# A change to a kernel

A Trainium2 kernel in Tile. Each change is traced through the code before it is run; then its result is given, and at the end why.

## The inputs

From the reference program:

~~~python
D_MODEL = 1024
BATCH = 1
SEQ = 1024
DEPTH = 2
HEAD_DIM = 64
N_MIXERS = 2
A_Q_HEADS = 16
A_KV_HEADS = 4
A_HALF_WINDOW = 128
B_GROUPS = ((128, 1), (512, 4), (2048, 16))
B_Q_HEADS = 8
B_KV_HEADS = 2
D_FF = -(-8 * D_MODEL // (3 * 256)) * 256
A_QKV = (A_Q_HEADS + 2 * A_KV_HEADS) * HEAD_DIM
B_QKV = len(B_GROUPS) * (B_Q_HEADS + 2 * B_KV_HEADS) * HEAD_DIM
A_OUT = A_Q_HEADS * HEAD_DIM
B_OUT = B_Q_HEADS * HEAD_DIM
N_A_LAYERS = (DEPTH + 1) // 2
N_B_LAYERS = DEPTH // 2
RMS_EPS = 1e-6
NEG = -1e30
kernel_name = "hybrid_window_dilated_alibi_encoder"
_drawn_inputs = setup_inputs
def setup_inputs(seed: int = 0) -> dict:
    key = jax.random.key(seed)
    ks = jax.random.split(key, 16)
    D = D_MODEL
    nrm = lambda k, shape, scale: jax.random.normal(k, shape, jnp.float32) * scale
    return {
        "x": nrm(ks[0], (BATCH, SEQ, D), 1.0),
        "c": nrm(ks[1], (BATCH, D), 1.0),
        "ada_w": nrm(ks[2], (DEPTH, D, 6 * D), 0.5 * D ** -0.5),
        "ada_b": nrm(ks[3], (DEPTH, 6 * D), 0.1),
        "norm_mix": 1.0 + nrm(ks[4], (DEPTH, D), 0.05),
        "norm_ffn": 1.0 + nrm(ks[5], (DEPTH, D), 0.05),
        "ffn_w_in": nrm(ks[6], (DEPTH, D, 2 * D_FF), D ** -0.5),
        "ffn_w_out": nrm(ks[7], (DEPTH, D_FF, D), D_FF ** -0.5),
        "a_w_in": nrm(ks[8], (N_A_LAYERS, D, A_QKV), D ** -0.5),
        "a_w_out": nrm(ks[9], (N_A_LAYERS, A_OUT, D), A_OUT ** -0.5),
        "a_sink": nrm(ks[10], (N_A_LAYERS, A_Q_HEADS), 0.5),
        "b_w_in": nrm(ks[11], (N_B_LAYERS, D, B_QKV), D ** -0.5),
        "b_w_out": nrm(ks[12], (N_B_LAYERS, B_OUT, D), B_OUT ** -0.5),
        "final_norm": 1.0 + nrm(ks[13], (D,), 0.05),
    }
def setup_inputs(seed=0):
    import zlib
    import numpy as np
    out = dict(_drawn_inputs(seed))
    spreads = {}
    factors = {'norm_mix': 5.23, 'a_sink': 64.0}
    for name, (base, spread) in spreads.items():
        noise = np.random.default_rng([zlib.crc32(name.encode()), seed]).standard_normal(out[name].shape)
        drawn = base * np.exp(spread * noise) if base else spread * noise
        out[name] = jnp.asarray(drawn.astype(out[name].dtype))
    for name, factor in factors.items():
        out[name] = (out[name] * factor).astype(out[name].dtype)
    return out
~~~

## The kernel

This version passes the check below. Parts that the changes do not touch are left out, as marked.

~~~python
from collections import deque
from contextlib import ExitStack
import concourse.bass as bass
import concourse.tile as tile
from concourse import mybir
F = mybir.dt.float32
R = mybir.dt.float32r
I32 = mybir.dt.int32
AF = mybir.ActivationFunctionType
ALU = mybir.AluOpType
AX = mybir.AxisListType
P = 128
D = 1024
KT = D // P
T = 1024
HT = 512
NF = 22
# ... lines 18 to 25 left out
V_NM, V_NF, V_FN, V_C, V_AB = 0, 16, 32, 40, 48
V_W = 144
N_FIRST = 6
# ... lines 29 to 31 left out
PRE_BUFS = 4, 1
PRE = (2,) * 14
PRE_LAG = 4
N_DVE = 5
A_BUFS = 2
RAW1 = 3
FILL_A = ((0, 1), (2, 1), (3, 6), (4.5, 6), (19, 62), (31, 120), (31.5, 121), (32, 136))
FILL_B = ((0, 38), (4, 47), (8, 56), (17, 76), (19, 81), (20, 98), (20.5, 98), (22, 100), (33, 143), (38, 158), (41.5, 192), (60, 214))
# ... lines 40 to 49 stand in the diff
WAITS = (0, 2, 2, 1)
FIRST_D = tuple((d, 1) for d in range(8))
N_MAX = max(n for _, n in FIRST_D)
def f32(ap):
    return ap.bitcast(F)
def halves(t):
    return slice(t * HT, (t + 1) * HT)
def head_rows(par):
    return slice(64 * par, 64 * par + 64), slice(64 - 64 * par, 128 - 64 * par)
def run(steps):
    for _ in steps:
        pass
class Trunk:
# ... lines 63 to 69 stand in the diff
        return self.tc.tile_pool(name=name, bufs=1, reuse_waits="tile")
    def psum(self, name):
        return self.tc.tile_pool(name=name, bufs=1, space=bass.MemoryType.PSUM, reuse_waits="tile")
    def setup(self):
        nc, ctx, a = self.nc, self.ctx, self.a
        self.const = ctx.enter_context(self.sb("const"))
        self.main = ctx.enter_context(self.sb("main"))
        self.psn = ctx.enter_context(self.psum("psn"))
        self.banks = deque([(self.psn, "d", 2)])
        self.wslots = deque([(self.main, 2)])
        self.norm_bank = self.bank
# ... lines 81 to 83 left out
        self.vec = c.tile([P, V_W], F, name="vec")
        self.ones = c.tile([P, P], F, name="ones")
        self.cond = c.tile([P, KT], F, name="cond")
        self.mod = c.tile([P, 2, 48], F, name="mod")
# ... lines 88 to 90 left out
        nc.sync.dma_start(self.vec, a["vec"])
        nc.vector.memset(self.ones, 1.0)
        nc.scalar.activation(self.cond, self.vec[:, V_C:V_C + KT], AF.Silu)
    def setup_late(self):
# ... lines 95 to 97 left out
        nc.gpsimd.tensor_scalar(self.sink[:, 1], self.sink[:, 0], -1.0, None, op0=ALU.mult)
    def ada_columns(self, layer, acc, tr, pool, cols):
        nc = self.nc
        n = acc.shape[1] // P
        nc.vector.transpose(tr, acc)
        red = pool.tile([P, 4 * n], F, name="ada_r", tag="ada_r", bufs=2)
        nc.vector.tensor_reduce(red, tr.rearrange("p (b j) -> p b j", j=32), axis=AX.X, op=ALU.add)
        yield
        ps = self.norm_bank()
        rv = red.rearrange("p (j b) -> p b j", b=4)
        for b in range(4):
            nc.tensor.matmul(ps[32 * b:32 * b + 32, 0:n], lhsT=self.cst[:, C_SEL:C_SEL + 32], rhs=rv[:, b], start=True, stop=True)
        bias = self.vec[:, V_AB + 48 * layer:V_AB + 48 * layer + 48]
        nc.vector.tensor_tensor(self.mod[:, layer, cols], ps[:, 0:n], bias[:, cols], op=ALU.add)
    def ada_gain(self, layer, j, k0, k1):
# ... lines 113 to 126 stand in the diff
                else:
                    nc.vector.scalar_tensor_tensor(acc, w, s, acc, op0=ALU.mult, op1=ALU.add)
# ... lines 129 to 153 stand in the diff
    def load_w(self, src, w):
        pool, n = self.raw[0]
        self.raw.rotate(1)
        raw = pool.tile([P, D], F, name="raw", tag="raw", bufs=n)
        self.nc.sync.dma_start(raw, src)
        self.split_w(w, raw)
        return w
    def fetch(self):
        key = self.plan.popleft()
        src = self.a[key[0]][key[1:]]
        pool, n = self.wslots[0]
        self.wslots.rotate(-1)
        self.ready.append((key, self.load_w(src, pool.tile([P, 2, D], R, name="w", tag="w", bufs=n))))
    def weight(self, *key):
        while len(self.ready) < len(self.wslots) and self.plan:
            self.fetch()
        got, w = self.ready.popleft()
# ... lines 171 to 177 stand in the diff
            nc.scalar.activation(ssq, x, AF.Square)
        else:
            tag, n = self.sq
            sq = pool.tile([P, HT], F, name="sq", tag=tag, bufs=n)
            nc.scalar.activation(sq, x, AF.Square)
            self.summed = nc.vector.tensor_tensor(ssq, ssq, sq, op=ALU.add).ins
    def rms(self, ssq, eng=None):
        nc = self.nc
        ps = self.norm_bank()
        for j in range(4):
            mm = nc.tensor.matmul(ps[:, j:j + 1], lhsT=ssq[:, j * P:(j + 1) * P], rhs=self.ones[:, 0:1], start=True, stop=True)
        self.norm_mm = [mm.ins]
        st = self.main.tile([P, 3, 4], F, name="st", tag="nst", bufs=2)
        v, y, t = st[:, 0], st[:, 1], st[:, 2]
        nc.scalar.activation(v, ps[:, 0:4], AF.Copy, bias=EPS, scale=1.0 / D)
        e = eng or nc.gpsimd
        e.tensor_scalar(y.bitcast(I32), v.bitcast(I32), -0.5, float(0x5F3759DF), op0=ALU.mult, op1=ALU.add)
        for _ in range(3):
            e.tensor_tensor(t, y, y, op=ALU.mult)
            if eng is nc.vector:
                e.scalar_tensor_tensor(t, t, -0.5, v, op0=ALU.mult, op1=ALU.mult)
                self.newton = e.scalar_tensor_tensor(y, t, 1.5, y, op0=ALU.add, op1=ALU.mult).ins
            else:
                e.tensor_tensor(t, t, v, op=ALU.mult)
                e.tensor_scalar(t, t, -0.5, 1.5, op0=ALU.mult, op1=ALU.add)
                e.tensor_tensor(y, y, t, op=ALU.mult)
        rb = self.norm_bank()
# ... lines 205 to 208 left out
    def htile(self, shape, dtype=R):
        return self.main.tile([P] + shape, dtype, name="h", tag="h", bufs=8)
    def modulate(self, x, k, rb, layer, j, pool, h, low="v"):
# ... lines 212 to 223 left out
        for _ in range(KT // 2):
# ... lines 225 to 227 left out
    def norm_half(self, xs, ssq, layer, j, pool, eng=None, lows="v" * KT):
# ... lines 229 to 233 left out
    def acc3(self, ps, w, x, first, last):
        mm = self.nc.tensor.matmul
        mm(ps, lhsT=w[0], rhs=x[0], start=first, stop=False)
        mm(ps, lhsT=w[0], rhs=x[1], start=False, stop=False)
        mm(ps, lhsT=w[1], rhs=x[0], start=False, stop=last)
    def project_steps(self, ps, w, h, n=KT):
# ... lines 240 to 244 left out
    def project(self, ps, w, h):
        run(self.project_steps(ps, w, h))
# ... lines 247 to 252 left out
    def weave(self, unit, first, second):
        got = None
        gens = deque(g for g in (second, first) if g is not None)
        n = 0
        while gens:
# ... lines 258 to 261 left out
            except StopIteration as e:
                if g is first:
                    got = e.value
# ... lines 265 to 267 left out
        return got
# ... lines 269 to 277 left out
    def fill_step(self):
        self.made += 1
        with ExitStack() as es:
            if len(self.marks) > self.look:
                es.enter_context(self.tc.issue_after(self.marks[-1 - self.look]))
# ... lines 283 to 285 left out
                self.fill.popleft()
    def project_rows(self, ps, w, h, c):
        ws = [(v[:, 0, k], v[:, 1, k]) for v in w for k in range(v.shape[2])]
        for k in range(KT):
# ... lines 290 to 312 stand in the diff
        return pool.tile([P, HT], F, name="ps_d", tag=tag, bufs=n)
# ... lines 314 to 333 stand in the diff
            pss[gu, t] = self.bank()
        pair = [self.project_steps(pss[gu, t], ws[gu], h) for gu in range(2)]
        for _ in range(KT):
            for p in pair:
                next(p, None)
            yield
# ... lines 340 to 397 stand in the diff
        tiles = [att.tile([P, per, width], F, name="p", tag="p", bufs=np) for _ in range(4 // per)]
        pt = [p[:, g] for p in tiles for g in range(per)]
        for p in tiles if zero else ():
            nc.gpsimd.memset(p[:, :, zero], 0.0)
        for g in range(4):
# ... lines 403 to 405 left out
            self.marks.append(mm.ins)
            nc.vector.tensor_tensor_reduce(pt[g][:, lo:hi], ps[:, lo:hi], bias[g][:, lo:hi], -1.0,
                                           -NEG if sink is None else sink[1][:, g:g + 1],
                                           op0=ALU.add, op1=ALU.min, accum_out=n[:, g:g + 1])
            yield
        if sink is not None:
            st = att.tile([P, 2, 4], F, name="st", tag="st", bufs=6)
            e, r = st[:, 0], st[:, 1]
            nc.vector.tensor_tensor(e, sink[0], n, op=ALU.add)
# ... lines 415 to 419 left out
        nc.vector.tensor_tensor(l, l, e, op=ALU.add)
        nc.vector.reciprocal(r, l)
        for g in range(4):
            if g < 3:
                nc.vector.tensor_scalar(pt[g][:, lo:hi], pt[g][:, lo:hi], r[:, g:g + 1], None, op0=ALU.mult)
# ... lines 425 to 427 left out
    def weigh(self, psp, att, pt, chunks, out, low, par):
# ... lines 429 to 431 left out
        todo = []
# ... lines 433 to 448 left out
        for _ in range(WAITS[len(chunks)]):
# ... lines 450 to 457 left out
    def stack_q(self, ps, par, out, view=lambda ap: ap):
# ... lines 459 to 462 left out
    def bias_tiles(self, pool, dist, slopes, bufs, eng=None):
        bs = []
        for s in slopes:
            b = pool.tile([P, 384], F, name="bias", tag="bias", bufs=bufs)
            (eng or self.nc.gpsimd).tensor_scalar(b[:, 0:dist.shape[1]], dist, -s, None, op0=ALU.mult)
            bs.append(b)
        return bs
    def out_spill(self, t, d, ps, layer, x_src, x_dst, ssq, pool):
        nc = self.nc
        x = pool.tile([P, HT], F, name="xst", tag="t2", bufs=self.t2)
        nc.sync.dma_start(x, x_src[d, :, halves(t)])
        self.residual(x, ps, layer, 2, d)
        nc.sync.dma_start(x_dst[d], x)
        self.square(x, d, ssq, pool)
        got = self.att.tile([P, HT], F, name="xm", tag="q", bufs=16)
        nc.sync.dma_start(got, x_dst[d])
        return got
    def start(self):
# ... lines 481 to 483 left out
        self.kh = [att.tile([P, T], R, name=f"kh{i}") for i in range(4)]
        self.kl = [att.tile([P, T], R, name=f"kl{i}") for i in range(4)]
        self.vt = att.tile([P, 8, 4, P], R, name="vt")
        self.q = {}
        self.plan.extend(("a_w_q", 1, g) for g in range(4) if 6 + g >= N_FIRST)
        self.plan.extend(("a_w_k", j) for j in range(2))
        self.plan.extend(("a_w_q", p, g) for p in range(2) for g in range(4))
# ... lines 491 to 498 stand in the diff
        self.raw2 = self.raw2_es.enter_context(self.sb("raw2"))
        with self.sb("start") as st, self.sb("first") as sf, self.psum("ps_start") as psp:
            xs = [[], []]
            ssq1 = st.tile([P, HT], F, name="ssq1")
            def load_x(t, i):
                xs[t].append(self.htile([4, HT], F) if (t, i) == (1, 0) else st.tile([P, 4, HT], F, name="xs", tag="xs", bufs=2))
                for k in range(0, 4, 2):
                    nc.sync.dma_start(xs[t][i][:, k:k + 2], a["x"][4 * i + k:4 * i + k + 2, :, halves(t)].rearrange("k p q -> p k q"))
            def tiles(t):
                return [xs[t][k // 4][:, k % 4] for k in range(KT)]
            self.norm_bank = lambda: psp.tile([P, HT], F, name="ps_n", tag="n")
# ... lines 510 to 512 left out
            ssq = self.new_ssq(sf)
            for k in range(KT):
                self.square(tiles(0)[k], k, ssq, st)
            rb = self.rms(ssq, nc.vector)
            pss = [self.bank() for _ in range(2)] + [psp.tile([P, HT], F, name=f"ps{i}") for i in range(N_FIRST - 2)]
            h = [self.new_h()]
            wss, raws = [], []
            def load_ada(d0, n):
                ws = []
                for i in range(n):
                    w = self.htile([2 * D], F)
                    nc.sync.dma_start(w, a[f"ada_w0_{d0}"][:, 2 * i * D:2 * (i + 1) * D])
                    ws += [w[:, c:c + 2 * P * n] for c in range(0, 2 * D, 2 * P * n)]
                wss.append(ws)
                for d in range(d0, d0 + n):
                    raw = sf.tile([P, N_FIRST * P], F, name="raw1", tag="raw1", bufs=RAW1)
# ... lines 529 to 532 left out
            for ci, (d0, n) in enumerate(FIRST_D):
# ... lines 534 to 538 left out
                acc, acc2, pr = (sf.tile([P, 2 * P * N_MAX], F, name="acc0", tag=tag, bufs=A_BUFS)[:, 0:2 * P * n] for tag in ("acc0", "acc1", "acc2"))
# ... lines 540 to 565 left out
            for i in range(2):
                self.q_out_a(0, i, 0, pss[i])
            for j in range(2):
                self.k_out_a(j, 0, pss[2 + j])
            for i in range(4, N_FIRST):
                self.q_out_a((i - 2) // 4, (i - 2) % 4, 0, pss[i])
            self.raw = deque([(self.main, 1), (self.raw2, 1)])
            with self.tc.issue_after(self.loaded):
                for _ in range(2):
                    self.fetch()
                load_x(1, 1)
            for k in range(KT):
                self.square(tiles(1)[k], k, ssq1, st)
            h.append(self.norm_half(tiles(1), ssq1, 0, 0, st, lows=LOWS["start"]))
        return h
    def k_out_a(self, j, t, ps):
        nc = self.nc
        for par in range(2):
            own, other = head_rows(par)
            hd = self.kh[2 * j + par]
            nc.scalar.activation(hd[own, halves(t)], ps[own], AF.Copy)
            nc.scalar.activation(hd[other, halves(t)], ps[own], AF.Copy)
            low = self.kl[2 * j + par]
            self.evac = nc.vector.tensor_tensor(low[own, halves(t)], ps[own], f32(hd[own, halves(t)]), op=ALU.subtract).ins
            nc.gpsimd.tensor_copy(low[other, halves(t)], f32(low[own, halves(t)]))
    def q_out_a(self, p, g, t, ps):
        for par in range(2):
            o = self.att.tile([P, HT], R, name="q", tag="q", bufs=16)
            self.stack_q(ps, par, o)
# ... lines 595 to 601 stand in the diff
        self.banks = deque([(self.psn, "d", 2)])
        self.wslots = deque([(self.main, 2)])
        self.norm_bank = self.bank
        kh, kl, vt, q = self.kh, self.kl, self.vt, self.q
        x_mid = self.dram.tile([KT, P, HT], F, name="x_mid_a")
        def k_tile(j, t):
            ps = self.bank()
            self.project(ps, self.weight("a_w_k", j), h[t])
            self.k_out_a(j, t, ps)
        def v_tile(w, tb):
            ps = self.bank()[:, 0:256]
            self.project_rows(ps, w, h[tb // 4], slice((tb % 4) * P, (tb % 4) * P + P))
            pv = ps.rearrange("p (h d) -> p h d", d=64)
            nc.scalar.activation(vt[:, tb, :, 0:64], pv, AF.Copy)
            self.evac = nc.vector.tensor_tensor(vt[:, tb, :, 64:128], pv, f32(vt[:, tb, :, 0:64]), op=ALU.subtract).ins
        def q_tile(p, g, t):
            ps = self.bank()
            yield from self.project_steps(ps, self.weight("a_w_q", p, g), h[t])
            self.q_out_a(p, g, t, ps)
        with self.raw2_es, sb("pre_w") as prew, sb("pre") as pre:
            self.norm_bank = lambda: psp.tile([P, HT], F, name="ps_n", tag="o", bufs=2)
            self.banks += [(psp, tag, 2) for tag in BANKS_A]
            bg = self.ada_steps(0, (2, 3, 4), pre, *PRE_BUFS)
            self.ada_pe = PRE_PE
            w = prew.tile([P, 3, KT, 256], R, name="wv")[:, 0:2]
            todo = deque(PRE)
            done = []
            def step():
                done.append(self.evac)
                with ExitStack() as s:
                    if len(done) > PRE_LAG:
                        s.enter_context(self.tc.issue_after(done[-1 - PRE_LAG]))
                    for _ in range(todo.popleft()):
                        next(bg, None)
# ... lines 636 to 652 left out
        self.banks = deque([(self.psn, "d", 2)])
        self.norm_bank = self.bank
        wp, wk = (es.enter_context(sb(n)) for n in ("probs_a", "work_a"))
        self.raw = deque([(self.main, 1)])
# ... lines 657 to 680 left out
        def out_0(d):
            ps = self.bank()
            yield from out_proj(ps, d, oTs[0])
            if d == 0:
                spill["ssq"] = self.new_ssq(wk)
                spill["x"] = []
            spill["x"].append(self.out_spill(0, d, ps, layer, x_src, x_mid, spill["ssq"], wk))
            if d == KT - 1:
                spill["h"] = self.norm_half(spill["x"], spill["ssq"], layer, 1, wk)
# ... lines 690 to 692 left out
        pend = deque()
        for i, (t, hd, b) in enumerate(units):
            if i % 16 == 0:
                oTs.append([[self.htile([4, HT]) for _ in range(2)] for _ in range(2)])
# ... lines 697 to 703 left out
            pend.append((hd, b, pt, oTs[t]))
        while self.fill:
            self.fill_step()
        while pend:
# ... lines 708 to 714 stand in the diff
            nc.sync.dma_start(self.xs[0][k], x_mid[k])
        self.ffn_more()
        ssq = self.new_ssq(self.pool)
        for d in range(KT):
            ps = self.bank()
            run(out_proj(ps, d, oTs[1]))
            x = self.xs[1][d]
            nc.sync.dma_start(x, x_src[d, :, halves(1)])
# ... lines 723 to 732 stand in the diff
            self.plan.extend(("b_w_q", 2, g) for g in range(4))
        self.plan.extend([("b_w_k", 1)] * 2 + [("b_w_q", 1, g) for g in range(4)])
# ... lines 735 to 743 stand in the diff
        dram = self.dram
        vd = dram.tile([T, 3, 2, P], F, name="vd")
        qd = dram.tile([3, 4, 2, P, T], F, name="qd")
        od = [None, dram.tile([P, 4, T], F, name="od1"), dram.tile([P, 4, 2, HT], F, name="od2")]
        sd = [[dram.tile([2, 64, 64], F, name=f"sd{t}_{i}") for i in range(3)] for t in range(2)]
        ad = [[dram.tile([8, HT], F, name=f"ad{t}_{i}") for i in range(3)] for t in range(2)]
        es = ExitStack()
        psp = es.enter_context(self.psum("psb"))
        self.banks = deque([(self.psn, "d", 2)])
        self.wslots = deque([(self.main, 2)])
        self.norm_bank = self.bank
        kp = es.enter_context(sb("att_b"))
        self.raw = deque([(self.main, 1), (kp, 1)])
# ... lines 757 to 767 left out
        def part(gi, t, ap):
            if gi == 0:
                return ap[:, halves(t)]
# ... lines 771 to 786 left out
        def v_tile(w, tb, pool):
# ... lines 788 to 790 left out
            vs = pool.tile([P, 6, P], R, name="vs", tag="vs", bufs=2)
            nc.scalar.activation(vs[:, :, 0:64], pv, AF.Copy)
            nc.vector.tensor_tensor(vs[:, :, 64:128], pv, f32(vs[:, :, 0:64]), op=ALU.subtract)
            nc.sync.dma_start(vd[tb * P:(tb + 1) * P].rearrange("p g h d -> p (g h) d"), f32(vs))
        def q_tile(gi, g, t):
            ps = self.bank()
            yield from self.project_steps(ps, self.weight("b_w_q", gi, g), h[t])
            for par in range(2):
                o = kp.tile([P, HT], R, name="qo", tag="qo", bufs=3)
                n = (1, 4, 16)[gi]
                self.stack_q(ps, par, o if gi == 0 else o.rearrange("p (r i) -> p r i", r=n), view(gi))
                nc.sync.dma_start(qd[gi, g, par, :, halves(t)], f32(o))
        self.banks += [(psp, tag, 2) for tag in BANKS_B]
        with sb("pre_b") as pre:
            raws = [pre.tile([P, 768], F, name="rawv", tag="rawv", bufs=4) for _ in range(4)]
            w = []
            for t in range(2):
                run(k_tile(2, t))
# ... lines 809 to 811 left out
                for g in range(4):
                    run(q_tile(2, g, t))
                    if t == 0:
                        w.append(pre.tile([P, 2, 768], R, name=f"wv{g}"))
                        self.split_w(w[g], raws[g])
                if t == 0:
                    w = [x.rearrange("p s (k f) -> p s k f", f=384) for x in w]
# ... lines 819 to 825 stand in the diff
            src = vd[:, gi, kv]
            if gi == 0:
                nc.sync.dma_start(f32(v[:, 1:8]), src[64:T - 64].rearrange("(c p) d -> p c d", p=P))
                nc.sync.dma_start(f32(v[0:64, 0]), src[T - 64:T] if t else src[0:64])
                nc.gpsimd.memset(f32(v[64:128, 0]), 0.0)
# ... lines 831 to 838 left out
        def first(gi, kv, u, q2, bias, v):
            kh, kl = ks[gi]
            lo, hi, k0, bo, zero = 0, 256, 0, 0, None
            if gi == 0:
                lo, hi = (64 if u == 0 else 0), (192 if u == 7 else 256)
                k0 = u * P - 64
                chunks = [(lo, v[:, u], P), (P, v[:, (u + 1) % 8], P)]
                zero = slice(192, 256) if u == 7 else None
            elif gi == 1:
# ... lines 848 to 850 left out
                chunks = [(j * P, v[:, u // 2 * 2 + j], P) for j in range(2)]
                zero = slice(0, 64) if u % 2 else slice(192, 256)
            else:
                hi, k0 = P, u * P
                chunks = [(0, v[:, u], P)]
# ... lines 856 to 896 left out
        def alphas(t):
# ... lines 898 to 900 left out
            wt = wk.tile([64, 3, 64], F, name="wt", tag="wt", bufs=1)
# ... lines 902 to 921 left out
        def out_load(t, i):
            if t == 0:
                x = self.htile([2, 2, HT], F)
                got = [x[:, 0], x[:, 1]]
            else:
                got = [tile2(wk, *c) for c in (("q2", 2), ("pp", 3))[i:i + 1] * 2]
# ... lines 928 to 934 left out
        def combine_load(t, i):
            got = out_load(t, i)
            rest = (("p", 3),) * 3 if t == 1 and i == 0 else (("pp", 3), ("v", 2), ("v", 2))
# ... lines 938 to 942 left out
        def combine(t, i, got):
# ... lines 944 to 946 left out
            for j in range(2):
                g = 2 * i + j
                o2, o3, *al = (x[:, j] for x in got)
                s, w2, w3 = (wk.tile([P, HT], F, name=n, tag="t2", bufs=self.t2) for n in ("s", "w2", "w3"))
# ... lines 951 to 991 left out
        got = {}
        for i, (gi, kv, u) in enumerate(units):
# ... lines 994 to 1008 left out
            pend.append((gi, kv, u) + self.weave(i, first(gi, kv, u, q2, bias, v), second(*pend.popleft()) if len(pend) > 1 else None))
# ... lines 1010 to 1014 left out
            elif i == 33:
                stat_out(0, 0)
                alphas(0)
                got[0] = combine_load(0, 0)
            elif i in (35, 37):
                combine(0, (i - 35) // 2, got[0])
                if i == 35:
                    got[0] = combine_load(0, 1)
# ... lines 1023 to 1027 left out
        alphas(1)
        got = [combine_load(1, 0)]
        while pend:
            run(second(*pend.popleft()))
        got.append(combine_load(1, 1))
# ... lines 1033 to 1045 stand in the diff
            ps = self.bank()
            run(out_proj(ps, d, oTs[1]))
            x = self.xs[1][d]
            nc.sync.dma_start(x, x_src[d, :, halves(1)])
# ... lines 1050 to 1057 stand in the diff
        if self.layers[0] == 0:
            h = self.start()
        else:
            h = self.start_plain()
        x_src = a["x"]
        for n, layer in enumerate(self.layers):
            early = (self.layer_a if layer == 0 else self.layer_b)(h, x_src)
            last = n == len(self.layers) - 1
            h, self.ys = [], []
            x_src = None if last else self.dram.tile([KT, P, T], F, name="xd")
            def finish(t, ssq):
                if last:
                    rb = self.rms(ssq, nc.vector if t else None)
                    self.ys += [lambda k=k, rb=rb: final(t, k, rb) for k in range(KT)]
                    if t == 1:
                        with self.tc.issue_after(self.newton):
                            for y in self.ys:
                                y()
                else:
                    h.append(self.norm_half(self.xs[t], ssq, self.layers[n + 1], 0, self.pool, nc.vector, "v" * KT if t else LOWS["b_start"]))
                    for k in range(KT):
                        nc.sync.dma_start(x_src[k, :, halves(t)], self.xs[t][k])
            def final(t, k, rb):
# ... lines 1081 to 1087 stand in the diff
        nc, a = self.nc, self.a
        self.plan_b()
        self.setup_late()
        h = []
        with self.sb("startp") as st:
            run(self.ada_steps(1, range(6), st))
            for t in range(2):
                ssq = self.new_ssq(st)
                xs = [st.tile([P, HT], F, name=f"xs{t}_{k}") for k in range(KT)]
                for k in range(KT):
                    nc.sync.dma_start(xs[k], a["x"][k, :, halves(t)])
                    self.square(xs[k], k, ssq, st)
                h.append(self.norm_half(xs, ssq, 1, 0, st))
# ... lines 1101 to 1114 left out
def _arrays(np, i):
    c = np.ascontiguousarray
    def cols(w, idx):
# ... lines 1118 to 1165 left out
~~~

## The check

Each version is built for the chip and then run in the instruction-level simulator with its race detector on. The run must end, and the outputs must be finite and agree with the reference within bounds. A version can fail by a data race, a semaphore race, a deadlock, NaN or inf, wrong values, a read of memory that it has not written, or a refusal by the build. The simulator fills memory that was never written with NaN and refuses most reads of bytes that still belong to an earlier tile. Tile gives a tile its slot at its first write; tiles of one tag take their slots in the order in which the code first writes them, while other ready work may be reordered; a deadlock over slots is found when the kernel is built.

## Change 1, to the kernel above

~~~diff
--- before.py
+++ after.py
@@ -40,10 +40,13 @@
 BANKS_A, BANKS_B = "", "to"
 COMB = "vvvpvp", "vvpvvv"
 LOOK_A, LOOK_B = 3, 4
-EARLY_A = 3
-ORDER_A = "x0 raw act act2 wo aux t2 x1"
-ORDER_B = "t2 raw act act2 aux x0 wo x1"
-FFN_T2, FFN_SQ = 3, 2
+EARLY = 2
+ORDER_A = "x0 raw act wo aux t2 x1 w4 hx"
+ORDER_B = "t2 raw act aux x0 wo x1 w4 hx"
+FFN_T2 = 4
+SUMS = 3
+ACTS = 4
+BG_STEPS = 10
 LAST_N = 0, 0, 0, 0, 1, 1, 1, 2
 SUMS_AT = 2, 5
 LOWS = dict(start="pppvpppv", a_half1="vpvvpvvp", b_start="ppppvvvv", b_half0="vvvvpppp", b_half1="vvvpvvvp")
@@ -63,7 +66,7 @@
     def __init__(self, ctx, tc, a, out, layers=(0, 1)):
         self.tc, self.nc, self.a, self.out, self.layers = tc, tc.nc, a, out, layers
         self.ctx = ctx
-        self.t2, self.sq = 3, ("t2", 3)
+        self.t2, self.sq, self.ssq = 3, ("t2", 3), ("ssq", 1)
         self.plan, self.ready = deque(), deque()
         self.ada_pe = False
     def sb(self, name):
@@ -113,14 +116,14 @@
         off = (V_NF if j else V_NM) + 8 * layer
         self.nc.vector.scalar_tensor_tensor(self.gain[:, layer, j, k0:k1], self.mod[:, layer, 24 * j + 8 + k0:24 * j + 8 + k1], 1.0,
                                             self.vec[:, off + k0:off + k1], op0=ALU.add, op1=ALU.mult)
-    def ada_steps(self, layer, chunks, pool, bufs=2, abufs=1):
+    def ada_steps(self, layer, chunks, pool, bufs=2, abufs=1, width=D):
         nc = self.nc
         rest = iter(())
-        for c in chunks:
-            acc = pool.tile([P, D], F, name="ada_acc", tag="ada_acc", bufs=abufs)
+        for c0 in [c * D + e for c in chunks for e in range(0, D, width)]:
+            acc = pool.tile([P, width], F, name="ada_acc", tag="ada_acc", bufs=abufs)
             for k in range(KT):
-                w = pool.tile([P, D], F, name="ada_w", tag="ada_w", bufs=bufs)
-                nc.sync.dma_start(w, self.a["ada_w"][layer, k * P:(k + 1) * P, c * D:(c + 1) * D])
+                w = pool.tile([P, width], F, name="ada_w", tag="ada_w", bufs=bufs)
+                nc.sync.dma_start(w, self.a["ada_w"][layer, k * P:(k + 1) * P, c0:c0 + width])
                 s = self.cond[:, k:k + 1]
                 if k == 0:
                     nc.vector.tensor_scalar(acc, w, s, None, op0=ALU.mult)
@@ -129,25 +132,25 @@
                 if k == ADA_LATE:
                     run(rest)
                 yield
-            rest = self.ada_end(layer, c, acc, pool, bufs)
+            rest = self.ada_end(layer, c0 // P, acc, pool, bufs)
             next(rest)
             yield
         run(rest)
-    def ada_end(self, layer, c, acc, pool, bufs):
+    def ada_end(self, layer, j0, acc, pool, bufs):
+        n = acc.shape[1] // P
+        cols = slice(j0, j0 + n)
         if self.ada_pe:
             yield
             ps = self.norm_bank()
-            for j in range(KT):
+            for j in range(n):
                 self.nc.tensor.matmul(ps[:, j:j + 1], lhsT=acc[:, j * P:(j + 1) * P], rhs=self.ones[:, 0:1], start=True, stop=True)
-            cols = slice(8 * c, 8 * c + 8)
-            self.nc.vector.tensor_tensor(self.mod[:, layer, cols], ps[:, 0:KT], self.vec[:, V_AB + 48 * layer:V_AB + 48 * layer + 48][:, cols], op=ALU.add)
-            if c in (1, 4):
-                self.ada_gain(layer, c // 3, 0, KT)
-            return
-        tr = pool.tile([P, D], F, name="ada_t", tag="ada_w", bufs=bufs)
-        yield from self.ada_columns(layer, acc, tr, pool, slice(8 * c, 8 * c + 8))
+            self.nc.vector.tensor_tensor(self.mod[:, layer, cols], ps[:, 0:n], self.vec[:, V_AB + 48 * layer:V_AB + 48 * layer + 48][:, cols], op=ALU.add)
+        else:
+            tr = pool.tile([P, n * P], F, name="ada_t", tag="ada_w", bufs=bufs)
+            yield from self.ada_columns(layer, acc, tr, pool, cols)
+        c = j0 // 8
         if c in (1, 4):
-            self.ada_gain(layer, c // 3, 0, KT)
+            self.ada_gain(layer, c // 3, j0 % 8, j0 % 8 + n)
     def split_w(self, w, raw):
         self.nc.scalar.activation(w[:, 0], raw, AF.Copy)
         self.nc.gpsimd.tensor_tensor(w[:, 1], raw, f32(w[:, 0]), op=ALU.subtract)
@@ -171,7 +174,8 @@
         assert got == key, (got, key)
         return w
     def new_ssq(self, pool):
-        return pool.tile([P, HT], F, name="ssq", tag="ssq", bufs=1)
+        tag, n = self.ssq
+        return pool.tile([P, HT], F, name="ssq", tag=tag, bufs=n)
     def square(self, x, k, ssq, pool):
         nc = self.nc
         if k == 0:
@@ -290,23 +294,23 @@
             self.acc3(ps, (h[k][0][:, c], h[k][1][:, c]), ws[k], k == 0, k == KT - 1)
     def residual(self, x, ps, layer, c, d):
         self.nc.vector.scalar_tensor_tensor(x, ps, self.mod[:, layer, c * 8 + d:c * 8 + d + 1], x, op0=ALU.mult, op1=ALU.add)
-    def ffn_begin(self, layer, name, n_act, order):
-        self.layer, self.n_act = layer, n_act
+    def ffn_begin(self, layer, name, order):
+        self.layer = layer
         self.fes = ExitStack()
         pools = {n: self.fes.enter_context(self.sb(n + "_" + name)) for n in order.split()}
-        self.pool, praw, self.pact, self.pact2, self.paux, px0, self.pwo, px1 = (pools[n] for n in ("t2", "raw", "act", "act2", "aux", "x0", "wo", "x1"))
+        self.pool, praw, self.pact, self.paux, px0, self.pwo, px1, self.pw4, self.phx = (pools[n] for n in ("t2", "raw", "act", "aux", "x0", "wo", "x1", "w4", "hx"))
         self.psf = self.fes.enter_context(self.psum("psf_" + name))
-        self.t2, self.sq = FFN_T2, ("sq", FFN_SQ)
-        self.raw = deque([(self.main, 1), (praw, 1)])
+        self.t2, self.sq, self.ssq = FFN_T2, ("t2", FFN_T2), ("sum", SUMS)
+        self.raw = deque([(self.main, 1), (praw, 2), (praw, 2)])
         self.wslots = deque([(self.main, 2)])
-        self.banks = deque([(self.psf, "d", 6)])
+        self.banks = deque([(self.psf, "b", 6), (self.psf, "b", 6), (self.psf, "b", 6), (self.psn, "d", 2)])
         self.norm_bank = lambda: self.psn.tile([P, HT], F, name="ps_d", tag="d", bufs=2)
         self.xs = [[pool.tile([P, HT], F, name=f"x{t}_{k}") for k in range(KT)] for t, pool in enumerate((px0, px1))]
         self.hf = [None, None]
-        self.acts, self.wos = {}, {}
+        self.acts = {}
         self.bg = None
     def ffn_more(self):
-        self.wslots = deque([(self.main, 2)] * 2 + [(self.paux, 1)])
+        self.wslots = deque([(self.main, 2)] * 2)
     def bank(self):
         pool, tag, n = self.banks[0]
         self.banks.rotate(-1)
@@ -314,20 +318,20 @@
     def step(self):
         if self.bg is not None:
             next(self.bg, None)
-    def act_tile(self, f):
-        if f not in self.acts:
-            pool, n = (self.pact2, 1) if f % self.n_act == 3 else (self.pact, 3)
-            self.acts[f] = pool.tile([P, 2, T], R, name="act", tag="act", bufs=n)
-        return self.acts[f]
+    def act_tile(self, f, t):
+        if (f, t) not in self.acts:
+            self.acts[f, t] = self.pact.tile([P, 2, HT], R, name="act", tag="act", bufs=ACTS)
+        return self.acts[f, t]
+    def split_act(self, f, t, u):
+        act = self.act_tile(f, t)
+        self.nc.scalar.activation(act[:, 0], u, AF.Copy)
+        self.nc.vector.tensor_tensor(act[:, 1], u, f32(act[:, 0]), op=ALU.subtract)
     def swiglu(self, f, t, gate, up):
         nc = self.nc
-        act = self.act_tile(f)
         s = self.pool.tile([P, HT], F, name="silu", tag="t2", bufs=self.t2)
         nc.scalar.activation(s, gate, AF.Silu)
-        u = self.pool.tile([P, HT], F, name="u", tag="t2", bufs=self.t2)
-        nc.vector.tensor_tensor(u, s, up, op=ALU.mult)
-        nc.scalar.activation(act[:, 0, halves(t)], u, AF.Copy)
-        nc.vector.tensor_tensor(act[:, 1, halves(t)], u, f32(act[:, 0, halves(t)]), op=ALU.subtract)
+        nc.vector.tensor_tensor(up, s, up, op=ALU.mult)
+        self.split_act(f, t, up)
     def up_steps(self, layer, f, h, pss, t):
         ws = [self.weight("ffn_w_in", layer, f, gu) for gu in range(2)]
         for gu in range(2):
@@ -340,58 +344,168 @@
     def up_early(self, layer, spill):
         spill["up"] = {}
         yield from self.up_steps(layer, 0, spill["h"], spill["up"], 0)
-    def up(self, f, ts=(0, 1)):
+    def up(self, f, t):
         pss = {}
-        if len(ts) == 1:
-            run(self.up_steps(self.layer, f, self.hf[ts[0]], pss, ts[0]))
-        else:
-            for gu in range(2):
-                w = self.weight("ffn_w_in", self.layer, f, gu)
-                for t in ts:
-                    pss[gu, t] = ps = self.bank()
-                    self.project(ps, w, self.hf[t])
-                    self.step()
-        for t in ts:
-            self.swiglu(f, t, pss[0, t], pss[1, t])
-        if 1 in ts:
-            self.wos[f] = self.pwo.tile([P, 2, D], R, name="wo", tag="wo", bufs=3)
-            self.load_w(self.a["ffn_w_out"][self.layer, f * P:(f + 1) * P, :], self.wos[f])
-    def down(self, fs, finish=None):
+        run(self.up_steps(self.layer, f, self.hf[t], pss, t))
+        self.swiglu(f, t, pss[0, t], pss[1, t])
+    def joined(self, h):
+        x = self.pool.tile([P, HT], F, name="hj", tag="t2", bufs=self.t2)
+        self.nc.vector.tensor_tensor(x, f32(h[0]), f32(h[1]), op=ALU.add)
+        return x
+    def split_h(self, h, x):
+        self.nc.scalar.activation(h[0], x, AF.Copy)
+        self.nc.vector.tensor_tensor(h[1], x, f32(h[0]), op=ALU.subtract)
+    def h_sums(self):
+        nc = self.nc
+        h0, h1 = self.hf
+        n = KT // 2
+        v = nc.vector.tensor_tensor
+        ts = {}
+        for i in (1, 2, 4):
+            tiles = [self.phx.tile([P, 2, 2, HT], R, name="hx", tag="hx", bufs=6) for _ in range(2)]
+            ts[i] = [(x[:, j, 0], x[:, j, 1]) for x in tiles for j in range(2)]
+        for k in range(n):
+            x, y = self.joined(h0[k]), self.joined(h1[k])
+            v(y, y, x, op=ALU.subtract)
+            self.split_h(ts[1][k], y)
+            x = self.joined(h1[k + n])
+            v(x, x, y, op=ALU.subtract)
+            self.split_h(ts[2][k], x)
+            y = self.joined(h0[k + n])
+            v(y, y, x, op=ALU.subtract)
+            self.split_h(ts[4][k], y)
+        self.hb = {"11": h0[:n], "21": h0[n:], "22": h1[n:], 1: ts[1], 2: ts[2], 4: ts[4]}
+    def h_last(self):
+        nc = self.nc
+        v = nc.vector.tensor_tensor
+        n = KT // 2
+        h1 = self.hf[1]
+        for k in range(n):
+            x, y = self.joined(h1[k + n]), self.joined(h1[k])
+            v(x, x, y, op=ALU.subtract)
+            self.split_h(h1[k], x)
+        self.hb[3] = h1[:n]
+    def seven(self, f, gu, use):
+        nc = self.nc
+        v = nc.vector.tensor_tensor
+        r = []
+        for i in range(2):
+            pool, n = self.raw[0]
+            self.raw.rotate(1)
+            r.append(pool.tile([P, D], F, name="raw", tag="raw", bufs=n))
+            nc.sync.dma_start(r[i], self.a["ffn_w_in"][self.layer, f + i, gu])
+        (a11, a12), (a21, a22) = ((x[:, 0:HT], x[:, HT:D]) for x in r)
+        def wt():
+            return self.main.tile([P, 2, D], R, name="w", tag="w", bufs=2)
+        w1 = wt()
+        self.split_w(w1, r[0])
+        w4 = self.pw4.tile([P, 2, HT], R, name="w4", tag="w4", bufs=2)
+        self.split_w(w4, a22)
+        v(a11, a11, a21, op=ALU.subtract)
+        v(a21, a21, a22, op=ALU.add)
+        v(a22, a22, a11, op=ALU.subtract)
+        v(a12, a12, a22, op=ALU.subtract)
+        w2 = wt()
+        self.split_w(w2, r[1])
+        w3 = wt()
+        self.split_w(w3, r[0])
+        def product(w, c, b):
+            ps = self.psf.tile([P, HT], F, name="ps_b", tag="b", bufs=6)
+            for k in range(KT // 2):
+                cc = slice(c * HT + k * P, c * HT + k * P + P)
+                self.acc3(ps, (w[:, 0, cc], w[:, 1, cc]), self.hb[b][k], k == 0, k == KT // 2 - 1)
+            return ps
+        def plus(ps, u):
+            got = self.pool.tile([P, HT], F, name="sum", tag="sum", bufs=SUMS)
+            v(got, ps, u, op=ALU.add)
+            return got
+        p1 = product(w1, 0, "11")
+        s1 = self.pool.tile([P, HT], F, name="sum", tag="sum", bufs=SUMS)
+        nc.scalar.activation(s1, p1, AF.Copy)
+        c11 = product(w1, 1, "21")
+        v(c11, c11, s1, op=ALU.add)
+        use(0, 0, c11)
+        u2 = plus(product(w2, 1, 2), s1)
+        p5 = product(w2, 0, 1)
+        u4 = plus(p5, u2)
+        c12 = product(w3, 1, "22")
+        v(c12, c12, u4, op=ALU.add)
+        use(0, 1, c12)
+        u3 = plus(product(w3, 0, 3), u2)
+        v(p5, p5, u3, op=ALU.add)
+        use(1, 1, p5)
+        c21 = product(w4, 0, 4)
+        v(c21, c21, u3, op=ALU.add)
+        use(1, 0, c21)
+    def gates(self, f):
+        got = {}
+        def use(i, t, ps):
+            got[i, t] = s = self.pool.tile([P, HT], F, name="silu", tag="t2", bufs=self.t2)
+            self.nc.scalar.activation(s, ps, AF.Silu)
+        self.seven(f, 0, use)
+        return got
+    def ups(self, f, got):
+        def use(i, t, ps):
+            self.nc.vector.tensor_tensor(ps, ps, got[i, t], op=ALU.mult)
+            self.split_act(f + i, t, ps)
+        self.seven(f, 1, use)
+    def load_wo(self, f, e, pool, tag, bufs):
+        pr, n = self.raw[0]
+        self.raw.rotate(1)
+        raw = pr.tile([P, D], F, name="raw", tag="raw", bufs=n)
+        self.nc.sync.dma_start(raw.rearrange("p (i d) -> p i d", i=2),
+                               self.a["ffn_w_out"][self.layer, f * P:(f + 2) * P, e * HT:(e + 1) * HT].rearrange("(i p) d -> p i d", p=P))
+        w = pool.tile([P, 2, D], R, name="w" if tag == "w" else "wo", tag=tag, bufs=bufs)
+        self.split_w(w, raw)
+        return w
+    def down_tile(self, f, wo, t, d):
+        ps = self.bank()
+        for i in range(2):
+            c = slice(i * HT + d % 4 * P, i * HT + d % 4 * P + P)
+            act = self.acts[f + i, t]
+            self.acc3(ps, (wo[:, 0, c], wo[:, 1, c]), (act[:, 0], act[:, 1]), i == 0, i == 1)
+        self.residual(self.xs[t][d], ps, self.layer, 5, d)
+    def down(self, f):
+        for e in range(2):
+            wo = self.load_wo(f, e, self.pwo, "wo", 1)
+            for t in range(2):
+                for d in range(4 * e, 4 * e + 4):
+                    self.down_tile(f, wo, t, d)
+    def down_last(self, f, finish):
+        wos = [self.load_wo(f, 0, self.pwo, "wo", 1), self.load_wo(f, 1, self.main, "w", 2)]
         for t in range(2):
-            ssq = self.new_ssq(self.pool) if finish else None
+            ssq = self.new_ssq(self.pool)
             for d in range(KT):
-                dd = slice(d * P, (d + 1) * P)
-                ps = self.bank()
                 with ExitStack() as es:
-                    if finish and t == 1 and d in SUMS_AT:
+                    if t == 1 and d in SUMS_AT:
                         es.enter_context(self.tc.issue_after(self.norm_mm[SUMS_AT.index(d)]))
-                    for f in fs:
-                        act, wo = self.acts[f], self.wos[f]
-                        self.acc3(ps, (wo[:, 0, dd], wo[:, 1, dd]), (act[:, 0, halves(t)], act[:, 1, halves(t)]), f == fs[0], f == fs[-1])
-                self.residual(self.xs[t][d], ps, self.layer, 5, d)
-                if finish:
-                    self.square(self.xs[t][d], d, ssq, self.pool)
-                    with self.tc.issue_after(self.summed):
-                        for y in self.ys[:LAST_N[d]]:
-                            y()
-                    del self.ys[:LAST_N[d]]
-            if finish:
-                if t == 1:
-                    self.norm_bank = self.bank
-                finish(t, ssq)
+                    self.down_tile(f, wos[d // 4], t, d)
+                self.square(self.xs[t][d], d, ssq, self.pool)
+                with self.tc.issue_after(self.summed):
+                    for y in self.ys[:LAST_N[d]]:
+                        y()
+                del self.ys[:LAST_N[d]]
+            if t == 1:
+                self.norm_bank = self.bank
+            finish(t, ssq)
     def plan_up(self, layer, *fs):
         self.plan.extend(("ffn_w_in", layer, f, gu) for f in fs for gu in range(2))
     def ffn(self, early, finish):
-        todo = []
-        blocks = [[0]] + [[f, f + 1] for f in range(1, NF - 3, 2)] + [[NF - 3, NF - 2, NF - 1]]
-        prev = None
-        for blk in blocks:
-            for i, f in enumerate(blk):
-                self.up(f, (1,) if f < early else (0, 1))
-                if i == 0 and prev:
-                    self.down(prev)
-            prev = blk
-        self.down(prev, finish)
+        self.h_sums()
+        for f in range(early):
+            self.up(f, 1)
+        self.h_last()
+        self.banks = deque([(self.psn, "d", 2)])
+        for f in range(0, early - 2, 2):
+            self.down(f)
+        for f in range(early, NF, 2):
+            got = self.gates(f)
+            self.down(f - 2)
+            self.ups(f, got)
+            for _ in range(BG_STEPS):
+                self.step()
+        self.banks = deque([(self.psf, "b", 6), (self.psf, "b", 6), (self.psf, "b", 6), (self.psn, "d", 2)])
+        self.down_last(NF - 2, finish)
     def probs(self, psp, att, qs, kh, kl, lo, hi, bias, sink, n, l, width, bufs, zero=None):
         nc = self.nc
         per, np = bufs
@@ -491,8 +605,8 @@
         self.plan.extend(("a_w_out", d) for d in range(KT))
         self.plan_up(0, 0)
         self.plan.extend(("a_w_out", d) for d in range(KT))
-        self.plan_up(0, *range(1, EARLY_A))
-        self.plan_up(0, *range(NF))
+        self.plan_up(0, *range(1, EARLY))
+        self.plan_up(0, *range(EARLY))
         if 1 in self.layers:
             self.plan_b()
         self.raw2_es = ExitStack()
@@ -595,7 +709,7 @@
             self.q[(p, g, par, t)] = o
     def layer_a(self, h, x_src):
         nc, a, sb = self.nc, self.a, self.sb
-        self.t2, self.sq = 4, ("t2", 4)
+        self.t2, self.sq, self.ssq = 4, ("t2", 4), ("ssq", 1)
         layer = 0
         es = ExitStack()
         psp = es.enter_context(self.psum("psa"))
@@ -708,7 +822,7 @@
             run(second(*pend.popleft()))
         es.close()
         self.kqv.close()
-        self.ffn_begin(layer, "a", 3, ORDER_A)
+        self.ffn_begin(layer, "a", ORDER_A)
         self.hf[0] = spill["h"]
         self.swiglu(0, 0, *(spill["up"][gu, 0] for gu in range(2)))
         for k in range(KT):
@@ -723,10 +837,10 @@
             self.residual(x, ps, layer, 2, d)
             self.square(x, d, ssq, self.pool)
         self.hf[1] = self.norm_half(self.xs[1], ssq, layer, 1, self.pool, lows=LOWS["a_half1"])
-        for f in range(1, EARLY_A):
-            self.up(f, (0,))
-        run(self.ada_steps(0, (5,), self.paux))
-        return EARLY_A
+        for f in range(1, EARLY):
+            self.up(f, 0)
+        run(self.ada_steps(0, (5,), self.paux, 1, width=HT))
+        return EARLY
     def plan_b(self):
         for t in range(2):
             self.plan.append(("b_w_k", 2))
@@ -735,9 +849,9 @@
         self.plan.extend([("b_w_q", 0, g) for g in range(4)] + [("b_w_k", 0)] * 2)
         self.plan.extend([("b_w_q", gi, g) for gi in (1, 0) for g in range(4)])
         self.plan.extend(("b_w_out", d) for d in range(4))
-        self.plan_up(1, 0, 1, 2)
+        self.plan_up(1, *range(EARLY))
         self.plan.extend(("b_w_out", d) for d in range(4))
-        self.plan_up(1, 3, *range(NF))
+        self.plan_up(1, *range(EARLY))
     def layer_b(self, h, x_src):
         nc, a, sb = self.nc, self.a, self.sb
         layer = 1
@@ -819,7 +933,7 @@
                 for tb in range(4 * t, 4 * t + 4):
                     v_tile(w, tb, pre)
         self.banks = deque([(self.psn, "d", 2)])
-        self.t2, self.sq = 3, ("t2", 3)
+        self.t2, self.sq, self.ssq = 3, ("t2", 3), ("ssq", 1)
         wk = es.enter_context(sb("work_b"))
         def v_load(gi, kv, t):
             v = wk.tile([P, 8, P], R, name="v", tag="v", bufs=2)
@@ -1033,13 +1147,13 @@
         for i in range(2):
             combine(1, i, got[i])
         es.close()
-        self.ffn_begin(layer, "b", 4, ORDER_B)
+        self.ffn_begin(layer, "b", ORDER_B)
         self.hf[0] = spill["h"]
         self.swiglu(0, 0, *(spill["up"][gu, 0] for gu in range(2)))
         for k in range(KT):
             nc.sync.dma_start(self.xs[0][k], spill["x"][k])
-        for f in (1, 2):
-            self.up(f, (0,))
+        for f in range(1, EARLY):
+            self.up(f, 0)
         self.ffn_more()
         ssq = self.new_ssq(self.pool)
         for d in range(KT):
@@ -1050,8 +1164,7 @@
             self.residual(x, ps, layer, 2, d)
             self.square(x, d, ssq, self.pool)
         self.hf[1] = self.norm_half(self.xs[1], ssq, layer, 1, self.pool, nc.vector, LOWS["b_half1"])
-        self.up(3, (0,))
-        return 4
+        return EARLY
     def run(self):
         nc, a = self.nc, self.a
         self.setup()
@@ -1081,7 +1194,7 @@
                 x = self.xs[t][k]
                 nc.vector.scalar_tensor_tensor(x, x, self.vec[:, V_FN + k:V_FN + k + 1], rb, op0=ALU.mult, op1=ALU.mult)
                 nc.sync.dma_start(self.out[k, :, halves(t)], x)
-            self.bg = None if last else self.ada_steps(self.layers[n + 1], (1, 0, 2, 3, 4, 5), self.paux)
+            self.bg = None if last else self.ada_steps(self.layers[n + 1], (1, 0, 2, 3, 4, 5), self.paux, 1, width=HT)
             self.ffn(early, finish)
             self.fes.close()
     def start_plain(self):
~~~

### Trace

1. The diff in order.
 - Constants: EARLY=2, new pool orders, FFN_T2=4, SUMS=3, ACTS=4, BG_STEPS=10.
 - `ada_steps`/`ada_end`: a `width` argument, column range `j0..j0+n`, gain range; touches `mod`, `gain`, tags `ada_acc`, `ada_w`.
 - `new_ssq`: tag from `self.ssq`.
 - `ffn_begin`: pools w4 and hx, PSUM tag "b" with 6 slots beside psn "d" with 2; `ffn_more` without aux.
 - `act_tile`/`split_act`/`swiglu`: one act per (f, t), product left in PSUM.
 - `h_sums`, `h_last`, `seven`, `gates`, `ups`: seven products in place of eight block products.
 - `load_wo`, `down_tile`, `down`, `down_last`, `ffn`: new down projection and schedule; plans shortened; background ada with width HT and one buffer.

2. `ada_steps` columns. For c=1, width 512: c0=1024 and 1536, j0=8 and 12, n=4, cols 8:12 and 12:16. The gain gets k0=0,k1=4, then 4,8. With c=4, j0=32 and 36 give `c // 3`=1, ranges 0:4 and 4:8. In `ada_columns`, `n = acc.shape[1] // P` is 4, red has 16 columns, and `rv[:, b]` has 4. The indices agree.

3. Algebra of `seven`. Row block i is f+i, column block t is the sequence half, and the contraction halves are k 0..3 and 4..7.
 - `v(a11, a11, a21, subtract)` gives a11-a21. `v(a21, a21, a22, add)` gives a21+a22. `v(a22, a22, a11, subtract)` gives a22-a11+a21. `v(a12, a12, a22, subtract)` gives a12-a22+a11-a21.
 - w2 is [a21+a22 | a21+a22-a11]; w3 is [a11-a21 | the last sum]; w1 and w4 are split before the in-place edits, which Tile orders as write-after-read.
 - `h_sums`: ts[1]=b12-b11, ts[2]=b22-b12+b11, ts[4]=b21-ts[2]. `h_last`: b22-b12.
 - c11=P1+P2; c12=P1+P6+P5+P3; c22=P1+P6+P7+P5; c21=P1+P6+P7+P4, with P4 already sign-flipped. These are the Winograd sums. No wrong value here.

4. Does `h_last` destroy something still needed? It writes `h1[0..3]`. Readers of the original are `up(f, 1)` for f=0,1, issued before it, and `h_sums`, also before it. "22" uses h1[4..7], which stay. Closed by the order `h_sums()`, `up(f, 1)`, `h_last()`.

5. Operand legality. `v(c11, c11, s1)` has one PSUM input, as have `plus`, `v(p5, p5, u3)`, `tensor_tensor(up, s, up)` and `tensor_tensor(ps, ps, got[i, t])`. The PSUM page allows at most one PSUM tensor input on VectorE and 4-byte writes; outputs are F. GpSimd `split_w` touches SBUF only.

6. PSUM banks: 6 of "b" plus 2 of "d" is 8. In `seven`, p5 lives from its product to c22 while c12 and P7 are made; at most four are live. `down` rotates only over psn "d". Each product has its own `start` and a bank of its own. Closed.

7. Slots. act: f-2 and f-1 times t make 4; `down(f - 2)` is written before `ups(f, got)`, so the four free up. t2: `gates` holds 4 silu tiles; `down` and the background take none of that tag. sum: s1, u2, u4, then u3 after s1 is spent. hx: three keys times two tiles is 6.

8. Main tag "w": can it jam? After `up(1, 1)` in layer A, `weight` has prefetched one `b_w_k` tile, which keeps one of 2 slots until layer B. w1, w2, w3 then pass through the other. w1 is finished after c11's product, w2 after p5, w3 after P7. None needs a second slot, and `down_last` takes one for `wos[1]`. No cycle.

9. SBUF space. The FFN pools: t2 8192 + sum 6144 + raw 8192 + act 16384 + wo 8192 + aux about 4224 + x0 and x1 32768 + w4 8192 + hx 49152 = 141440. Main, before padding: h 65536 + w 16384 + raw 4096 + nst 96 = 86112. Together 227552 bytes, plus printed const tiles vec 576, ones 512, cond 32, mod 384: 229056, against 229376 for 224 KiB. The earlier kernel already needs over 213344 bytes, more than 208 KiB, so the full 16 KiB of the scratch reserve described in the Trainium skill's page on SBUF evidently is not charged here. The widths of `cst`, `gain` and `sink` are in left-out lines, so a refusal for space is a serious possibility but cannot be established.

10. Background ada for layer B. `self.ada_steps(self.layers[n + 1], (1, 0, 2, 3, 4, 5), self.paux, 1, width=HT)` has 6*2=12 chunks. Each chunk yields 8 times in the k loop and once after `next(rest)`: 9. The total is 108 yields, and a 109th `next` runs the last `rest`.
 How many calls come? `step()` is left only in `for _ in range(BG_STEPS): self.step()`, inside `for f in range(early, NF, 2)`. With early=2 and NF=22, f is 2,4,...,20: 10 trips, 100 calls. The old `up` called it four times for each of f=3..21, 76 calls against 55 needed; those calls are removed.
 First trip: chunk 0 and one row of chunk 1. Middle trip, f=10: calls 41 to 50, ending in chunk 5. Last trip: calls 91 to 100. Call 99 ends chunk 10 with its accumulator made. Call 100 is k=0 of chunk 11, c0=5632.

11. Does anything finish it? `down_last`, `down_tile` and the printed `finish` call no step, and `self.fes.close()` closes the aux pool straight afterwards; `ffn_begin` then sets `self.bg = None`. No printed line runs the remainder. So columns 44:48 of `self.mod[:, 1]` are never written. Chunk 10's `rest`, columns 40:44, waits for `k == ADA_LATE` of chunk 11, and comes only if that constant is 0.

12. Who reads them? Layer B's `down_tile` calls `self.residual(self.xs[t][d], ps, self.layer, 5, d)`, which reads column 5*8+d. For d=4..7 that is 44..47. `mod` is a tile of the const pool, which is opened first and stays open, so the read is not of an earlier tile's bytes; the unwritten bytes hold the NaN fill. If that read were let through, `x = ps * NaN + x` would make xs NaN at the first such d, the square sum and rms would follow, and the whole output would be affected.

13. Weighing. The seven-product algebra, slots and banks hold on the printed lines. The unfinished generator is certain on every schedule; the space total is very tight and could stop the build first, but rests on unprinted widths. The forecast is NaN from the unwritten gate columns in layer B's FFN, which could also be reported as a read of unwritten memory.

Verdict before the run: it produces NaN or inf (chance of passing: 6 in 100).

### Result

The version was refused by the build.

~~~text
ValueError: Not enough space for pool "hx_a" with 48 kb per partition, max_allocated=0 in MemoryType.SB. There was 46.25 kb per partition left
  Pool allocated at kernel.py:300
  line 1274, in kernel: with tile.TileContext(nc, schedule_with_timeline_sim=True) as tc, ExitStack() as ctx:
~~~

## Trying a fix

The message says `hx_a` asks for 48 kb per partition and 46.25 kb is left, so 1.75 kb is missing. The request is six `hx` tiles of 8192 bytes, added in `h_sums`; `hx` stands last in `ORDER_A`, so it meets what the other pools leave. Step 9 saw this risk without settling it. A repair must free at least 1792 bytes. `SUMS = 3` buys 6144 bytes, yet in `seven` `s1` is dead once `u2` exists, and `u2` is dead once `u3` exists. Updating `s1` in place leaves only `u4` beside it, so two slots serve and 2048 bytes return. `hx`, the four silu tiles and the four act tiles are all needed. Steps 10 to 12 name a second fault: 100 calls against 109, mended by `BG_STEPS`.

~~~diff
--- before.py
+++ after.py
@@ -45,7 +45,7 @@
 ORDER_B = "t2 raw act aux x0 wo x1 w4 hx"
 FFN_T2 = 4
-SUMS = 3
+SUMS = 2
 ACTS = 4
-BG_STEPS = 10
+BG_STEPS = 11
 LAST_N = 0, 0, 0, 0, 1, 1, 1, 2
 SUMS_AT = 2, 5
@@ -426,15 +426,15 @@
         v(c11, c11, s1, op=ALU.add)
         use(0, 0, c11)
-        u2 = plus(product(w2, 1, 2), s1)
+        v(s1, product(w2, 1, 2), s1, op=ALU.add)
         p5 = product(w2, 0, 1)
-        u4 = plus(p5, u2)
+        u4 = plus(p5, s1)
         c12 = product(w3, 1, "22")
         v(c12, c12, u4, op=ALU.add)
         use(0, 1, c12)
-        u3 = plus(product(w3, 0, 3), u2)
-        v(p5, p5, u3, op=ALU.add)
+        v(s1, product(w3, 0, 3), s1, op=ALU.add)
+        v(p5, p5, s1, op=ALU.add)
         use(1, 1, p5)
         c21 = product(w4, 0, 4)
-        v(c21, c21, u3, op=ALU.add)
+        v(c21, c21, s1, op=ALU.add)
         use(1, 0, c21)
     def gates(self, f):
~~~

The free space becomes 48.25 kb against 48 kb, a margin of 256 bytes, and the `_b` pools ask for no more. The in-place sums keep their values, since `c11` and `u4` read `s1` before each rewrite. Eleven calls in ten trips make 110, past the 109 that finish the generator before `down_last`. What remains is a slot deadlock on main `w` or a value bound on the seven products; neither shows on the printed lines, so a pass is likelier than not. Chance of passing: 77 in 100.

The patched version passed the check.

The run passes, so the pool now fits and no deadlock over slots or breach of a value bound followed; the patched version was not run on a chip. The patch cures the shortage. It gives up the third sum slot, with the room that slot left for overlap. With at most two sums live in the written order, `SUMS = 2` alone might have served. No run tested `BG_STEPS` alone; draining `self.bg` after the loop was another place for that mend.

## Why change 1 failed

A pool's whole size must be free among the pools open with it; this comes from the build's message. Before the change no `hx` pool stood behind the others in `ORDER_A`, and that protected these lines.

The generator has a rule of its own, from the code: every column that a later layer reads must be written before that layer reads it. The earlier `up` made more calls than its generator needed.

On a chip. The build refuses this version, so no program exists and nothing reaches a chip.

The trace in hindsight. Step 9 had the right place and a correct sum, 229056 of 229376 bytes, but stopped at "cannot be established". By that sum only 320 bytes were free, and uses of the omitted tiles bound their size from below. `self.gain[:, layer, j, k0:k1]` implies 2 × 2 × 8 floats, 128 bytes. `C_SEL:C_SEL + 32` implies at least 128 bytes for `cst`. `self.sink[:, 0]` and `self.sink[:, 1]` over `A_Q_HEADS = 16` imply about 128 more. That is about 384 bytes, above 320, before any padding, taking the 224 KiB of the Trainium skill's page on SBUF as the limit.

Step 13 then ranked a run-time fault above a refusal that comes before any run.

The counts in steps 10 to 12 hold on recount. The outcome that those steps predict was never run, because the build refused the version first and the patched version makes 110 calls.

To carry over. When a change adds a large last-opened pool and the printed sum leaves a few hundred bytes, bound each tile with an omitted shape by the indices used on it before calling the total open. Rank a space refusal ahead of any run-time fault.
